# A change to a kernel

A Trainium2 kernel in Tile. Each change is traced through the code before it is run; then its result is given, and at the end why.

## The inputs

From the reference program:

~~~python
D_MODEL = 2048
BATCH = 1
SEQ = 512
DEPTH = 1
CHUNK = 64
PLE_DIM = 256
EPS = 1e-6
ATT_HEAD_DIM = 64
ATT_WIDTH = D_MODEL // 2
ATT_HEADS = ATT_WIDTH // ATT_HEAD_DIM
BAND_CHUNKS = 9
MAX_REL_DIST = 256
GLA_HEADS = 4
GLA_WIDTH = D_MODEL // 2
GLA_DV = GLA_WIDTH // GLA_HEADS
GLA_KEY_WIDTH = GLA_WIDTH // 2
GLA_DK = GLA_KEY_WIDTH // GLA_HEADS
GLA_GATE_RANK = 16
GLA_GATE_TAU = 16.0
MIX_WIDTH = ATT_WIDTH + GLA_WIDTH
IN_SPLITS = (ATT_WIDTH, ATT_WIDTH, ATT_WIDTH,
             GLA_KEY_WIDTH, GLA_KEY_WIDTH,
             GLA_WIDTH, GLA_WIDTH,
             GLA_GATE_RANK)
IN_PROJ_WIDTH = sum(IN_SPLITS)
D_FF = 5632
CONV_WIDTH = 3
kernel_name = "hybrid_chunked_attn_gla_convffn_ple"
_drawn_inputs = setup_inputs
def setup_inputs(seed: int = 0) -> dict:
    key = jax.random.key(seed)
    ks = jax.random.split(key, 20)
    f32 = jnp.float32
    def nrm(k, shape, scale):
        return jax.random.normal(k, shape, f32) * scale
    def gain(k, shape):
        return 1.0 + 0.05 * jax.random.normal(k, shape, f32)
    return {
        "x": nrm(ks[0], (BATCH, SEQ, D_MODEL), 1.0),
        "p": nrm(ks[1], (DEPTH, BATCH, SEQ, PLE_DIM), 1.0),
        "norm_mix_w": gain(ks[2], (DEPTH, D_MODEL)),
        "w_in": nrm(ks[3], (DEPTH, D_MODEL, IN_PROJ_WIDTH), D_MODEL ** -0.5),
        "att_rel_bias": nrm(ks[4], (DEPTH, ATT_HEADS, 2 * MAX_REL_DIST + 1), 0.3),
        "w_gla_gate_up": nrm(ks[5], (DEPTH, GLA_GATE_RANK, GLA_KEY_WIDTH), GLA_GATE_RANK ** -0.5),
        "b_gla_gate": nrm(ks[6], (DEPTH, GLA_KEY_WIDTH), 0.5),
        "gla_norm_w": gain(ks[7], (DEPTH, GLA_DV)),
        "w_out": nrm(ks[8], (DEPTH, MIX_WIDTH, D_MODEL), MIX_WIDTH ** -0.5),
        "norm_ffn_w": gain(ks[9], (DEPTH, D_MODEL)),
        "w_ffn_up": nrm(ks[10], (DEPTH, D_MODEL, 2 * D_FF), D_MODEL ** -0.5),
        "w_ffn_conv": nrm(ks[11], (DEPTH, CONV_WIDTH, 2 * D_FF), CONV_WIDTH ** -0.5),
        "b_ffn_conv": nrm(ks[12], (DEPTH, 2 * D_FF), 0.02),
        "w_ffn_down": nrm(ks[13], (DEPTH, D_FF, D_MODEL), D_FF ** -0.5),
        "norm_ple_w": gain(ks[14], (DEPTH, D_MODEL)),
        "w_ple_gate": nrm(ks[15], (DEPTH, D_MODEL, D_MODEL), D_MODEL ** -0.5),
        "w_ple_proj": nrm(ks[16], (DEPTH, PLE_DIM, D_MODEL), PLE_DIM ** -0.5),
        "final_norm_w": gain(ks[17], (D_MODEL,)),
    }
def setup_inputs(seed=0):
    import zlib
    import numpy as np
    out = dict(_drawn_inputs(seed))
    spreads = {}
    factors = {'gla_norm_w': 2.707, 'b_ffn_conv': 4.21, 'norm_ple_w': 21.289, 'att_rel_bias': 3.219}
    for name, (base, spread) in spreads.items():
        noise = np.random.default_rng([zlib.crc32(name.encode()), seed]).standard_normal(out[name].shape)
        drawn = base * np.exp(spread * noise) if base else spread * noise
        out[name] = __import__('jax').numpy.asarray(drawn.astype(out[name].dtype))
    for name, factor in factors.items():
        out[name] = (out[name] * factor).astype(out[name].dtype)
    return out
~~~

## The kernel

This version passes the check below. Parts that the changes do not touch are left out, as marked.

~~~python
from contextlib import ExitStack
import concourse.bass as bass
import concourse.tile as tile
from concourse import mybir
from concourse.masks import make_identity
from concourse._compat import with_exitstack
F32 = mybir.dt.float32
F32R = mybir.dt.float32r
I32 = mybir.dt.int32
AF = mybir.ActivationFunctionType
ALU = mybir.AluOpType
P = 128
T = 512
D = 2048
KD = D // P
CHUNK = 64
NCH = T // CHUNK
TT = T // P
# ... lines 19 to 37 left out
def encoder_block(ctx: ExitStack, tc: tile.TileContext, A, out):
    nc = tc.nc
    PSUM = bass.MemoryType.PSUM
    cp = ctx.enter_context(tc.tile_pool(name="const", bufs=1))
    tp = ctx.enter_context(tc.tile_pool(name="tmp", bufs=1))
    pg = ctx.enter_context(tc.tile_pool(name="pages", bufs=1))
    dp = ctx.enter_context(tc.tile_pool(name="dram", bufs=1, space=bass.MemoryType.DRAM))
    hp = ctx.enter_context(tc.tile_pool(name="h", bufs=1))
    pp_ = ctx.enter_context(tc.tile_pool(name="banks", bufs=1, space=PSUM, reuse_waits="tile"))
# ... lines 47 to 57 left out
    vec, act, ten = InOrder(nc.vector), InOrder(nc.scalar), InOrder(nc.tensor)
    syn, pool = InOrder(nc.sync), InOrder(nc.gpsimd)
    def in_order(on, loads=False):
        for e in (vec, act, ten):
            e.on = on
        syn.on = pool.on = loads
# ... lines 64 to 70 left out
    for t in range(4):
        pp_.tile([P, T], F32, tag=f"b{t}", name="unused")
    pw = pp_.tile([P, T], F32, tag="b4", name="pw")
# ... lines 74 to 77 left out
    rtok = cp.tile([P, TT], F32, name="rtok")
# ... lines 79 to 81 left out
    def use_rings(new):
# ... lines 83 to 101 left out
    def token_roots(dst):
# ... lines 103 to 134 left out
    def store_pair(xd, k, a, b, t=None):
        t = (page("x", "tp") if t is None else t).rearrange("p (o t) -> p o t", o=4)
        a0, a1, b0, b1 = a[:, 0:256], a[:, 256:512], b[:, 0:256], b[:, 256:512]
# ... lines 138 to 142 left out
        vec.tensor_tensor(ops["N1"], a0, a1, ALU.subtract)
        store("N1")
        vec.tensor_tensor(ops["T3"], b1, a1, ALU.subtract)
        store("T3")
        vec.scalar_tensor_tensor(ops["N2"], ops["N1"], -1.0, b1, ALU.mult, ALU.subtract)
# ... lines 148 to 161 left out
    def aux_bank(name):
        nbank[0] += 1
        return pp_.tile([P, T], F32, tag=aux_tags[nbank[0] % len(aux_tags)], name=name)
    class Stage:
        def __init__(self, name, units, kb, xd, weights, after, sums, edge, last=PLAIN, begin=None, begin_at=0,
                     chained=False, pace=None, late=(), single=False, ends=(None, None)):
# ... lines 168 to 197 left out
        def split(self, op, g, body=True, tails=(0, 1)):
            w = self.n[g] * 256
            t = self.x[op, g]
            raw = t[:, 1, :w]
# ... lines 202 to 313 left out
    def prep_high(i, own=None):
# ... lines 315 to 332 left out
        raw = unit.w[key]
# ... lines 334 to 337 left out
    def prep_low(p):
        if p:
            unit, key, hi, lo, raw = p
            vec.tensor_tensor(lo, raw, hi.bitcast(F32), ALU.subtract)
            used(unit, key)
    banks = [f"b{i}" for i in range(3)]
    def bank(name):
        tag = banks.pop(0)
        return tag, pp_.tile([P, T], F32, tag=tag, name=name)
    def product(unit, prod, at=None, between=None):
# ... lines 348 to 365 left out
    def collect(unit, prod):
# ... lines 367 to 376 left out
        quarter, sign = {"P1": ("C11", 1), "P2": ("C11", 1), "P6": ("C12", 1), "P5": ("C22", -1),
# ... lines 378 to 380 left out
        if quarter not in unit.have:
# ... lines 382 to 401 left out
    def squares(unit, at, c=slice(0, T)):
# ... lines 403 to 408 left out
        def add(s):
            if (unit, s) in sqt:
                vec.tensor_tensor(acc[:, c], acc[:, c], sqt[unit, s], ALU.add)
        return [(at + i, k, lambda f=f, s=s: f(s)) for i, k, f, s in ((0, 2, square, 0), (1, 1, add, 0), (1, 2, square, 1),
                                                                      (2, 1, add, 1))]
# ... lines 414 to 418 left out
    def last_quarter(nxt, col):
        def quarter(unit, name):
            m, s, h = unit.u, int(name[1]) - 1, int(name[2]) - 1
            c = slice(256 * h, 256 * h + 256)
            a0, a1, b0, b1 = (unit.o[:, i // 2, 256 * (i % 2):256 * (i % 2) + 256] for i in range(4))
            if name == "C11":
                t = page("x", "tp").rearrange("p (o t) -> p o t", o=4)
                nxt().tail[unit.last] = dict(R11=a0, R21=b0, R22=b1, N1=t[:, 0, :], T3=t[:, 1, :], N2=t[:, 2, :], T4=t[:, 3, :])
            t = nxt().tail[unit.last]
            def add():
                vec.tensor_tensor(unit.xs[:, s, c], unit.o[:, s, c], unit.xs[:, s, c], ALU.add)
            def scale():
                act.activation(unit.o[:, s, c], unit.xs[:, s, c], AF.Copy, scale=col[:, m + 8 * s:m + 8 * s + 1])
            def parts():
                if name == "C12":
                    vec.tensor_tensor(t["N1"], a0, a1, ALU.subtract)
                    vec.scalar_tensor_tensor(t["N2"], t["N1"], -1.0, b1, ALU.mult, ALU.subtract)
                    vec.tensor_tensor(t["T3"], b1, a1, ALU.subtract)
                if name == "C21":
                    vec.scalar_tensor_tensor(t["T4"], t["N2"], -1.0, b0, ALU.mult, ALU.subtract)
            agenda[now[0] + 1] += [(1, add), (2, scale)]
            agenda[now[0] + 2].append((1, parts))
        return quarter
# ... lines 442 to 448 left out
    def grow(unit):
        nc.gpsimd.dma_start(streams[1][unit.u], unit.o, accum_op=ALU.add)
# ... lines 451 to 453 left out
    held = {}
    def after_up(unit):
# ... lines 456 to 459 left out
        def tap(s, j):
# ... lines 461 to 464 left out
            else:
                d = 2 - j
                vec.scalar_tensor_tensor(c[:, d:], u[:, :T - d], cw[:, blk, j:j + 1], c[:, d:], ALU.mult, ALU.add)
# ... lines 468 to 485 left out
    def after_gate(unit):
        o, xs = unit.o, unit.xs
        return [(0, 1, lambda: vec.tensor_tensor(o, o, rb2, ALU.mult)),
                (0, 2, lambda: act.activation(o, o, AF.Sigmoid)),
                (1, 1, lambda: vec.tensor_tensor(o, o, unit.pp, ALU.mult)),
                (2, 1, lambda: vec.tensor_tensor(xs, xs, o, ALU.add)),
# ... lines 492 to 494 left out
    stages = [Stage("wo", list(range(8)), 8, mixd, blk2(A["w_out"]), after_norm(streams[1], h2d, nffn), "s3", "dma", ends=("memory", None),
                    begin=lambda u: load_x(streams[0], u), begin_at=10, chained=True)]
    order, f0, slots = [], 0, {}
    for ci, n in enumerate(CHUNKS):
        for k in range(n // 2):
            for second in range(2):
                f = f0 + k + second * n // 2
                order.append(f)
                slots[f] = (ci, k, second)
        f0 += n
    stages.append(Stage("up", order, 8, h2d, lambda f, q: A["w_up"][f + FB * (q[1] == "2"), int(q[2]) - 1], after_up,
                        "dma", "dma", ends=("memory", None), chained=True, pace=(22, 5.8), late={-FB: -1, -3: 2, -2: 6, -1: 12}))
    stages[0].quarter = last_quarter(lambda: stages[3], nffn)
    for u in stages[1].units:
        u.slot = slots[u.u]
# ... lines 510 to 533 left out
    def attend(unit):
# ... lines 535 to 540 left out
        def load_e():
            for s in range(2):
                nc.sync.dma_start(bias[0][:, s, :], A["bias"][2 * b + s])
        def mask():
            vec.memset(bias[0][0:64, :, T - CHUNK:T], NEG)
        def load_v():
            M["V"] = tile_("va", T).rearrange("p (k v) -> p k v", k=TT)
            nc.sync.dma_start(M["V"], vad[b])
# ... lines 549 to 557 left out
        def low():
            for s in range(2):
                a, z = slice(s * 64, s * 64 + 64), slice(64 - s * 64, 128 - s * 64)
                vec.scalar_tensor_tensor(M["Q", s][z], o[a, 0, :], 0.125, M["Q", s][a].bitcast(F32), ALU.mult, ALU.subtract)
                vec.tensor_tensor(M["Kl", s][a], o[a, 1, :], M["Kh", s][a].bitcast(F32), ALU.subtract)
# ... lines 563 to 575 left out
        def soft(h):
            t, at = (tile_("scb", 768) if h == 1 else tile_("sc", 1024)), 0
            for s in range(2):
                for i, qt in enumerate(TILES[h]):
                    n = P * (qt + 1)
                    sc = M["sc", s, qt] = t[:, at:at + n]
                    mx = M["mx", s, qt] = tile_("mx", 4, bufs=8)
                    at += n
                    vec.tensor_tensor_reduce(sc, M["psc", s, h][:, 256 * i:256 * i + n], bias[0][:, s, T - n:T], 1.0, -3.0e38,
                                             ALU.add, ALU.max, mx[:, 0:1])
# ... lines 586 to 606 left out
        def values(h):
            if h == 0:
                M["y"] = pp_.tile([P, T], F32, tag="b3", name="py")
            for i, qt in enumerate(TILES[h]):
                for kt in range(qt + 1):
                    for s in range(2):
                        o = (2 * i + kt) * P
                        ten.matmul(M["y"][s * 64:(s + 1) * 64, qt * P:(qt + 1) * P], M["V"][:, kt, s * 64:(s + 1) * 64],
# ... lines 615 to 620 left out
        if b % 2:
            items.append((12, 1, lambda: store_pair(mixd, b // 2, ypair[0][:, 0, :], ypair[0][:, 1, :])))
# ... lines 623 to 633 left out
            vec.tensor_tensor(unit.o, unit.o, M["on"], ALU.mult)
# ... lines 635 to 641 left out
    def front_weights(u, q):
        j = ({"1": u, "2": 8 + u}[q[1]] if u < 8 else 24 + 2 * (u - 8) + (q[1] == "2") if u < 12 else
             {"1": 20, "2": 16}[q[1]] + u - 12)
        return A["w_blk"][j, int(q[2]) - 1]
# ... lines 646 to 648 left out
    embed = Stage("pp", [0, 1, 2, 3], 8, None, lambda u, q: A["w_ple_proj"][u], lambda u: [], "dma", "dma", single=True)
    for u in embed.units:
        u.order, u.uses, u.made = ("PP",), dict(L11=1), set()
    for ci, n in enumerate(CHUNKS):
        stages.append(Stage(f"dn{ci}", list(range(8)), n // 2, gd[ci], blk2(A[f"w_dn{ci}"]),
# ... lines 654 to 656 left out
    stages.append(Stage("pg", list(range(8)), 8, h3d, blk2(A["w_ple_gate"]), after_gate, "dma", "dma", last=HALVES, ends=("memory", None),
# ... lines 658 to 660 left out
    stages[4].quarter = last_quarter(lambda: stages[7], nple)
# ... lines 662 to 667 left out
    for st in stages:
        for group in st.groups:
# ... lines 670 to 673 left out
            need = [[(u, name) for name in (NEEDS[u.sums] if u.stage is not embed else ("L11",))] for u in group]
# ... lines 675 to 678 left out
    for unit, at in ((front.units[13], 1), (front.units[14], -2)):
        place(base[unit] + at)
# ... lines 681 to 684 left out
    for st in stages[2:]:
        for at in (3, *range(16, 7 * len(st.units) - 14, 21)):
            place(base[st.units[0]] + at)
    agenda = [[] for _ in range(len(steps) + 60)]
    now = [0]
    for a, b in zip(stages[2:], stages[3:]):
        i0 = base[a.units[-1]]
        for n, p in enumerate(PLAIN):
            op = PRODUCTS[p][1]
            for g in range(2):
# ... lines 695 to 697 left out
                at = 2 * n + (11 if g else 8)
                k = 3
                if g and b.chained and op in ("R21", "T4"):
                    at, k = max(at, 15), 0 if op == "R21" else 3
                if b.chained and op == "N1":
                    at = 17 + g
                agenda[i0 + start].append((0, lambda b=b, op=op, g=g: b.load(op, g)))
                agenda[i0 + at].append((k, lambda b=b, op=op, g=g: b.split(op, g)))
    i0 = base[front.units[-1]]
    for op, loads, splits, tail in (("R11", (1, 1), ((4, 9), (4, 9)), (8, 1)), ("R21", (6, 6), ((9, 3), (9, 3)), (10, 1)),
                                    ("N2", (11, 7), ((14, 3), (10, 3)), (12, 1)), ("N1", (7, 8), ((12, 3), (13, 3)), (14, 1)),
                                    ("T3", (9, 10), ((14, 3), (15, 3)), (16, 3)), ("R22", (11, 12), ((16, 3), (17, 3)), (18, 3)),
                                    ("T4", (13, 14), ((18, 3), (19, 3)), (20, 3))):
        for g in range(2):
            agenda[i0 + loads[g]].append((0, lambda op=op, g=g: wo.load(op, g)))
            agenda[i0 + splits[g][0]].append((splits[g][1], lambda op=op, g=g: wo.split(op, g, True, (0,) if g else ())))
        agenda[i0 + tail[0]].append((tail[1], lambda op=op: wo.split(op, 1, False, (1,))))
    def embedding_load(raw):
        nc.sync.dma_start(raw.rearrange("p (k t) -> p k t", k=2), A["p"].rearrange("k p t -> p k t"))
        return raw
    def embedding_split(raw):
        t = xtile("N2", 0, "ps")
        ps_[:] = [t[:, 0], t[:, 1]]
        act.activation(ps_[0], raw, AF.Copy)
        vec.tensor_tensor(ps_[1], raw, ps_[0].bitcast(F32), ALU.subtract)
    raws = {}
    agenda[i0 + 2].append((0, lambda: raws.update(p=embedding_load(pg.tile([P, 1024], F32, tag="u0", name="pT")))))
    agenda[i0 + 6].append((1, lambda: embedding_split(raws["p"])))
    def attention_done():
        actx.close()
        late.append(ctx.enter_context(tc.tile_pool(name="late", bufs=1, side="right", reuse_waits="tile")))
        use_rings(BACK_RINGS)
        banks.append("b3")
        free.extend(("r6", "r7", "r8"))
        issue()
        nc.sync.dma_start(cw, A["conv"])
    def more_banks():
        aux_tags[:] = ["b6", "b7"]
        banks.extend(("b4", "b5"))
# ... lines 737 to 739 left out
    for u in front.units[12:]:
        agenda[base[u] + 6].append((1, lambda u=u: scale_gate(u)))
    for i, f in enumerate(sum_chores(summed[:4])):
        agenda[11 + 5 * i].append((0, f))
    for i, f in enumerate(sum_chores(summed[4:])):
        agenda[base[stages[3].units[2]] + 5 * i].append((0, f))
    agenda[base[front.units[11]] + 7 + 12].append((5, attention_done))
    agenda[base[wo.units[0]]].append((0, more_banks))
    for st in stages:
        for group in st.groups:
            for n, u in enumerate(group):
                if st.begin:
# ... lines 752 to 756 left out
                    agenda[base[u] + n + wait].append((0, lambda u=u: u.stage.begin(u)))
    EARLY = {-10: (-3, "R21", 1), -7: (-2, "N2", 0), -6: (-1, "N2", 1)}
# ... lines 759 to 770 left out
    def spare(name):
        tag = free.pop(0)
# ... lines 773 to 778 left out
    def add_gated(unit, s, c):
        o, xs = unit.o[:, s, c], unit.xs[:, s, c]
        vec.tensor_tensor(o, o, unit.pp[:, s, c], ALU.mult)
        vec.tensor_tensor(xs, xs, o, ALU.add)
# ... lines 783 to 786 left out
    for n in range(2):
        agenda[end + 2].append((0, lambda n=n: reload(n)))
    agenda[end + 7].append((0, lambda: reload(2)))
    def gate_times(u):
        o, xs = u.o[:, 0, lo_half], u.xs[:, 0, lo_half]
        vec.tensor_tensor(o, o, u.pp[:, 0, lo_half], ALU.mult)
        vec.tensor_tensor(xs, xs, o, ALU.add)
# ... lines 794 to 796 left out
    def add_square(u, s, c):
        vec.tensor_tensor(acc[:, c], acc[:, c], sq_page[u][:, s, c], ALU.add)
    for n in range(2):
        u = stages[-1].units[n - 2]
        at = end + 4 + n
        agenda[at].append((1, lambda u=u: vec.tensor_tensor(u.o[:, 0, lo_half], u.o[:, 0, lo_half], rb[:, lo_half], ALU.mult)))
        agenda[at + 1].append((2, lambda u=u: act.activation(u.o[:, 0, lo_half], u.o[:, 0, lo_half], AF.Sigmoid)))
        agenda[at + 2].append((1, lambda u=u: gate_times(u)))
        agenda[end + 9].append((2, lambda u=u: square_first(u)))
# ... lines 806 to 811 left out
    def rstd_begin(ms):
        n = ms.shape[1]
        w = tp.tile([P, 4 * TT], F32, tag="tok", name="tok", bufs=2)
        vec.tensor_scalar(w[:, 0:n], ms, 1.0 / D, EPS, ALU.mult, ALU.add)
        act.activation(w[:, n:2 * n], w[:, 0:n], AF.Sqrt)
        return w[:, :4 * n]
    def rstd_end(w):
# ... lines 819 to 821 left out
        vec.tensor_tensor(t, y, y, ALU.mult)
        vec.scalar_tensor_tensor(t, t, -0.5, a, ALU.mult, ALU.mult)
        vec.scalar_tensor_tensor(r, t, 1.5, y, ALU.add, ALU.mult)
        return r
    norm = {}
    def norm_step(i):
        if i == 11:
            norm["ms"] = mean_square(slice(0, T))
        elif i == 12:
            norm["dg"] = tp.tile([P, T], F32, tag="dg", name="dg")
            r = rstd_end(norm["w"])
            for t in range(TT):
                vec.tensor_scalar(norm["dg"][:, t * P:(t + 1) * P], ident, r[:, t:t + 1], None, ALU.mult)
        elif i == 13:
            norm["pb"] = psum_aux("pb")
            ten.matmul(norm["pb"], ones, norm["dg"], start=True, stop=True)
        elif i == 14:
            act.activation(rb, norm["pb"], AF.Copy)
# ... lines 840 to 849 stand in the diff
    def value_load(v, p, j, parts=1):
        raw = V[v]["raw"][p, j] = page("wr", f"wv{v}_{p}{j}_r")
        src = value_page(v, "L21" if p == "P7" else PRODUCTS[p][0], j)
        for i in range(parts):
            c = slice(1024 // parts * i, 1024 // parts * (i + 1))
            syn.dma_start(raw[:, c], src[:, c])
    def sum_load(v, j):
        raw = gt(f"e{j}", 1024) if v == "g" else pg.tile([P, 1024], F32, tag=SUM_TAGS[j], name=f"wva_s{j}")
        V[v]["sum"][j] = raw
        syn.dma_start(raw, value_page(v, "L21", j))
    def sum_more(v, p, j, name):
# ... lines 861 to 870 stand in the diff
                    between()
                c = slice(1024 // parts * i, 1024 // parts * (i + 1))
                act.activation(hi[:, c], raw[:, c], AF.Copy)
                vec.tensor_tensor(lo[:, c], raw[:, c], hi[:, c].bitcast(F32), ALU.subtract)
    def value_step(n):
        if n + 4 < len(vpages) and vpages[n + 4][1] in ("P1", "P2", "P4"):
            value_load(*vpages[n + 4])
        value_split(n + 2)
        for f in plan.get(n, ()):
            f()
        v, prod, j = vpages[n]
        op, b = PRODUCTS[prod][1], PRODUCTS[prod][2] if prod != "P4" else "D"
        if b not in V[v]["banks"]:
            V[v]["banks"][b] = [pp_.tile([P, T], F32, tag=f"b{t}", name=f"v{v}{b}") for t in VALUE_BANKS[v + b]]
        fresh = prod in ("P1", "P2", "P4", "P5")
        hi, lo = V[v]["tiles"].pop((prod, j))
        for i in range(2):
            k = 2 * j + i
            x = front.piece(op, k)
            wh, wl = hi[:, i * T:(i + 1) * T], lo[:, i * T:(i + 1) * T]
            for t in range(2):
                acc2 = V[v]["banks"][b][t]
# ... lines 893 to 898 left out
    def value_slot(v, quarter):
        if (v, quarter) == ("g", "C11"):
            t = gt("t9", 1024)
            return [t[:, 0:T], t[:, T:2 * T]]
        if (v, quarter) == ("a", "C11"):
            return [gt("t8"), gt("S", 768)[:, :T]]
        if (v, quarter) == ("a", "C21"):
            t = gt("t9", 1024)
            return [t[:, 0:T], t[:, T:2 * T]]
        tag = {"C12": "r6", "C22": "u1", "C21": "c0"}[quarter]
        t = pg.tile([P, 2, T], F32, tag=tag, name=f"v{v}{quarter}")
        return [t[:, 0], t[:, 1]]
    def collect_first(v, quarter, b, sign=1):
        dst = V[v]["slots"][quarter] = value_slot(v, quarter)
        for i in range(2):
            act.activation(dst[i], V[v]["banks"][b][i], AF.Copy, scale=float(sign))
    def collect_more(v, quarter, b):
        for d, a in zip(V[v]["slots"][quarter], V[v]["banks"][b]):
            vec.tensor_tensor(d, d, a, ALU.add if quarter[1] == "1" else ALU.subtract)
    def value_scale(v, quarter):
        for i, d in enumerate(V[v]["slots"][quarter]):
            t = 2 * (int(quarter[2]) - 1) + i
            act.activation(d, d, AF.Copy, scale=rtok[:, t:t + 1])
    def value_out(v, quarter, i, on):
        c, t = int(quarter[1]) - 1, 2 * (int(quarter[2]) - 1) + i
        d = V[v]["slots"][quarter][i]
        if v == "g":
# ... lines 926 to 933 stand in the diff
    nc.gpsimd.memset(shim, 0.0)
    sums, minus = shim[:, 0:2 * TT], shim[:, 16:16 + KD // 2]
    xa.append(ctx.enter_context(tc.tile_pool(name="xa", bufs=1, side="right")))
    gctx = ExitStack()
    gp = gctx.enter_context(tc.tile_pool(name="gla", bufs=1, side="right"))
    def gt(tag, cols=T, dt=F32):
        return gp.tile([P, cols], dt, tag=tag, name="g_" + tag)
    causal = gp.tile([P, P], I32, name="causal")
    nc.gpsimd.memset(causal, 1)
    nc.gpsimd.affine_select(causal, causal, pattern=[[1, P]], compare_op=ALU.is_ge, fill=0, base=0, channel_multiplier=-1)
    ones_r = gp.tile([P, P], F32R, name="ones_r")
    dec = [gp.tile([P, 4 * NCH + TT], F32, name=f"dec{h}") for h in range(4)]
    G = {}
    for tag, cols_ in (("t9", 1024), ("t8", T), ("S", 768), *((f"e{i}", 1024) for i in range(4))):
        gt(tag, cols_)
    def gate_loads():
        t = G["raw"] = gt("e2", 1024)
        pool.memset(t[96:P, 0:T], 0.0)
        for i in range(3):
            syn.dma_start(t[32 * i:32 * i + 32, 0:T], A["gate_up"])
        syn.dma_start(t[:, T:T + 256], A["w_gate"])
# ... lines 955 to 961 stand in the diff
        vec.tensor_tensor(up2[64:96], upr[64:96], up2[64:96].bitcast(F32), ALU.subtract)
        for g in (glh, gls):
            act.activation(g[:, 512:608], ident[:, 0:96], AF.Copy, scale=0.0)
        gl3 = gl.rearrange("p (k r) -> p k r", r=16)
        g3 = glh[:, :512].rearrange("p (k r) -> p k r", r=32)
        s3 = gls[:, :512].rearrange("p (k r) -> p k r", r=32)
        both = G["raw"][:, 768:896].rearrange("p (k r) -> p k r", r=16)
        vec.tensor_tensor(both, gl3[:, 0:8], gl3[:, 8:16], ALU.add)
        for dst, src in ((g3, gl3), (s3[:, 0:8], both)):
            act.activation(dst[:, :, 0:16], src, AF.Copy)
            vec.tensor_tensor(dst[:, :, 16:32], src, dst[:, :, 0:16].bitcast(F32), ALU.subtract)
        act.activation(s3[:, 8:16], g3[:, 0:8].bitcast(F32), AF.Copy, scale=-1.0)
    held_tiles = {}
    def operand(op, g):
        if (op, g) not in held_tiles:
            held_tiles[op, g] = xtile(op, g, f"in_{op}{g}")
        return held_tiles[op, g]
    def x_load(kt, c):
        syn.dma_start(xslot(kt, "")[:, c], A["x"][kt][:, c])
    def split_weighted(dst, c, src, kt):
        col = nmix[:, kt:kt + 1]
        act.activation(dst[:, 0, c], src, AF.Copy, scale=col)
        vec.scalar_tensor_tensor(dst[:, 1, c], src, col, dst[:, 0, c].bitcast(F32), ALU.mult, ALU.subtract)
# ... lines 985 to 988 left out
    def right(k, half):
        t, o = operand(("R21", "N2")[k // 4], k // 2 % 2), k % 2 * 512
# ... lines 991 to 997 left out
    def differences(k, names):
# ... lines 999 to 1001 left out
        for name in names:
            if name == "N1":
                vec.tensor_tensor(n1, n1, t3, ALU.subtract)
            elif name == "T3":
                vec.scalar_tensor_tensor(t3, b[:, 256:512], plus, t3, ALU.mult, ALU.subtract)
            elif name == "N2":
                if k == 0:
                    mixed_page.append(gt("e3", 1024))
                mixed[k] = (mixed_page[0][:, 0:T] if k == 0 else mixed_page[0][:, T:2 * T] if k == 1 else gt("t8") if k == 2 else
                            gt("S", 768)[:, 0:T] if k == 3 else acc if k == 6 else rb if k == 7 else
                            tp.tile([P, T], F32, tag="sq" if k == 4 else "dg", name="mixed"))
                vec.scalar_tensor_tensor(mixed[k][:, 256:512], b[:, 256:512], neg, n1, ALU.mult, ALU.subtract)
            else:
                vec.scalar_tensor_tensor(mixed[k][:, 0:256], b[:, 0:256], neg, mixed[k][:, 256:512], ALU.mult, ALU.subtract)
    def spread_differences(k, *names):
        t = operand(*H_TAGS[k])
        at = [("N1", "T3", "T4", "N2").index(n) for n in names]
        src = xslot(k, "") if at[0] < 2 else mixed[k]
        o, w = 512 * (at[0] // 2), min(at) % 2 * 256
        w = slice(w, w + 256 * len(at))
        c = slice(o + w.start, o + w.stop)
        act.activation(t[:, 0, c], src[:, w], AF.Copy)
        vec.tensor_tensor(t[:, 1, c], src[:, w], t[:, 0, c].bitcast(F32), ALU.subtract)
        for i, name in zip(at, names):
# ... lines 1026 to 1028 left out
    def token_load(i):
        tokens[i] = page("wr", f"tokens{i}")
        syn.dma_start(tokens[i], A["xt"][i])
    def token_square(i):
        t = tokens.pop(i)
        act.activation(t, t, AF.Square, accum_out=sums[:, i:i + 1])
    def token_store():
        pool.dma_start(rootd.rearrange("t p -> p t"), rtok)
    def token_spread():
        syn.dma_start(rb, rootd.rearrange("t p -> (t p)")[None, :].broadcast_to([P, T]))
    def gate_rank():
        plr = G["plr"] = pp_.tile([P, T], F32, tag="b4", name="plr")
        for half, terms in enumerate(((("R11", "glh", 0), ("R21", "glh", 8)), (("R22", "gls", 0), ("T3", "gls", 8)))):
            c = slice(256 * half, 256 * half + 256)
            for op, g, at in terms:
                for k in range(8):
                    w = G[g][:, 32 * (at + k):32 * (at + k) + P]
                    for i in range(2):
                        ten.matmul(plr[:, c], w, front.piece(op, k)[:, i], start=at == k == i == 0,
                                   stop=at == 8 and k == 7 and i == 1)
    def gate_low():
        lr, lf = tp.tile([P, T], F32R, tag="sq", name="lr"), tp.tile([P, T], F32, tag="dg", name="lf")[0:32]
        G["lr"] = lr
        vec.tensor_tensor(lf, G["plr"][0:32, :], rb[0:32, :], ALU.mult)
        act.activation(lr[0:32], lf, AF.Copy)
        act.activation(lr[64:96], lf, AF.Copy)
        act.activation(lr[96:P], rb[96:P], AF.Copy, scale=0.0)
        vec.tensor_tensor(lr[32:64], lf, lr[0:32].bitcast(F32), ALU.subtract)
        reset = G["reset"] = gt("t8")
        pool.memset(reset, 1.0)
# ... lines 1059 to 1065 stand in the diff
            t = gt(f"e{h}", 1024)
            e = G["e", h] = t[:, 0:T]
            G["m", h] = t[:, T:2 * T]
            act.activation(e, G["pz", h], AF.Abs, bias=bgate[:, h:h + 1])
    def gate_min(hs):
        for h in hs:
            vec.tensor_scalar(G["m", h], G["pz", h], bgate[:, h:h + 1], 0.0, ALU.add, ALU.min)
    def gate_exp(hs):
        for h in hs:
            act.activation(G["e", h], G["e", h], AF.Exp, scale=-1.0)
    def gate_ln(hs):
        for h in hs:
            act.activation(G["e", h], G["e", h], AF.Ln, bias=1.0)
    def gate_sum(hs):
        for h in hs:
            vec.tensor_tensor(G["m", h], G["m", h], G["e", h], ALU.subtract)
    def gate_scan(hs):
        for h in hs:
            vec.tensor_tensor_scan(G["e", h], G["reset"], G["m", h], 0.0, ALU.mult, ALU.add)
    def gate_decay(hs):
        for h in hs:
            e = G["e", h]
            last = e.rearrange("p (c j) -> p c j", j=CHUNK)[:, :, CHUNK - 1:CHUNK]
            act.activation(dec[h][:, 0:NCH].rearrange("p (c j) -> p c j", j=1), last, AF.Exp, scale=1.0 / TAU)
            act.activation(G["m", h], e, AF.Exp, scale=1.0 / TAU)
            act.activation(e, e, AF.Exp, scale=-1.0 / TAU)
    def gate_small(hs):
        for h in hs:
            d = dec[h]
            part = lambda i, n=NCH: d[:, i * NCH:i * NCH + n].rearrange("p (t c) -> p t c", c=2 if n == NCH else 1)
            de, to_end, pair = part(0), part(1), part(4, TT)
            vec.tensor_tensor(pair, de[:, :, 0:1], de[:, :, 1:2], ALU.mult)
            vec.tensor_copy(to_end[:, :, 0:1], pair)
            vec.tensor_copy(to_end[:, :, 1:2], de[:, :, 1:2])
    def linear(unit):
        h = unit.u - 12
        k, q = unit.o[:, 0], unit.o[:, 1]
        en, eb, d = G["e", h], G["m", h], dec[h]
# ... lines 1104 to 1108 left out
        def load_v():
            both = gt("t9", 1024)
            M["V"] = [both[:, i * T:i * T + T].rearrange("p (t v) -> p t v", t=2) for i in range(2)]
            for i in range(2):
                tc.keep_in_program_order(nc.sync.dma_start(M["V"][i], vgd[h][:, 2 * i:2 * i + 2]))
        def scale():
            vec.tensor_tensor(unit.o, unit.o, rb2, ALU.mult)
        def keys():
            vec.tensor_tensor(en, k, en, ALU.mult)
            M["kd"] = gt("t8")
# ... lines 1119 to 1123 left out
        def turn():
# ... lines 1125 to 1130 left out
            for t in range(TT):
                e0, o0 = t * P, t * P + CHUNK
                ten.matmul(pat[0:CHUNK, o0:o0 + CHUNK], k[:, e0:e0 + CHUNK], eb[:, o0:o0 + CHUNK], start=True, stop=True)
        def mask():
            vec.copy_predicated(G["attn"].rearrange("p (t j) -> p t j", j=P), causal[:, None, :].broadcast_to([P, TT, P]),
                                M["pat"].rearrange("p (t j) -> p t j", j=P))
        def turned():
            act.activation(G["kT"], M["pkt"], AF.Copy)
        def from_start():
            vec.tensor_tensor(pairs_(eb)[:, :, 1], pairs_(eb)[:, :, 1], half(0, 0), ALU.mult)
        def updates():
            two = [psum_aux("pu") for _ in range(2)]
            M["pu"] = [two[0][:, 0:256], two[0][:, 256:512], two[1][:, 0:256]]
            for t in range(TT - 1):
                ten.matmul(M["pu"][t], G["kT"][:, token(t)], M["V"][t // 2][:, t % 2], start=True, stop=True)
        def states():
            S = gt("S", 768)
            M["S"] = [None] + [S[:, 256 * t:256 * t + 256] for t in range(3)]
            vec.tensor_copy(M["S"][1], M["pu"][0])
            for t in range(1, TT - 1):
                vec.scalar_tensor_tensor(M["S"][t + 1], M["S"][t], d[:, 4 * NCH + t:4 * NCH + t + 1], M["pu"][t], ALU.mult, ALU.add)
        def outputs():
            M["po"] = [psum_aux("po") for _ in range(2)]
            for v in range(2):
                for t in range(TT):
                    c = slice(v * P, v * P + P)
                    ten.matmul(M["po"][v][:, token(t)], M["V"][t // 2][:, t % 2, c], G["attn"][:, token(t)], start=True, stop=t == 0)
                    if t > 0:
                        ten.matmul(M["po"][v][:, token(t)], M["S"][t][:, c], eb[:, token(t)], start=False, stop=True)
        def out_squares():
            M["s2"] = gt("t8")
# ... lines 1162 to 1164 left out
            else:
                o = gt(f"e{h // 2}", 1024)
# ... lines 1167 to 1172 left out
        def square_sum():
            vec.tensor_tensor(M["s2"], M["s2"], M["sq"], ALU.add)
        def square_high():
            act.activation(G["s"][:, 0], M["s2"], AF.Copy)
        def square_low():
            s = G["s"]
            vec.tensor_tensor(s[:, 1], M["s2"], s[:, 0].bitcast(F32), ALU.subtract)
        def mean():
            M["ms"] = psum_aux("msw")
            for i in range(2):
                ten.matmul(M["ms"], ones_r, G["s"][:, i], start=i == 0, stop=i == 1)
        def root_low():
            M["a"] = acc
            vec.tensor_scalar(M["a"], M["ms"], 1.0 / 256, EPS, ALU.mult, ALU.add)
# ... lines 1187 to 1190 left out
        def root_end():
# ... lines 1192 to 1194 left out
            vec.scalar_tensor_tensor(rg, t, 1.5, rg, ALU.add, ALU.mult)
# ... lines 1196 to 1204 left out
    def linear_pages():
        t = pg.tile([P, 2, T], F32, tag="r7", name="attn_kT")
        G["attn"], G["kT"] = t[:, 0], t[:, 1]
        nc.gpsimd.memset(G["attn"], 0.0)
        G["s"] = pg.tile([P, 2, T], F32R, tag="r6", name="squares")
    def at_page(n, *fs):
        plan.setdefault(n, []).extend(fs)
    def give(tag):
        free.append(tag)
# ... lines 1214 to 1218 left out
    for n, *fs in (
            (0, (left, 2), (left, 3), (x_load, 4, lo_tokens), (x_load, 5, lo_tokens)),
            (1, (x_rest, 0)), (2, (left, 4), (left, 5), (x_load, 6, lo_tokens), (x_load, 7, lo_tokens)), (3, (x_rest, 1), (weigh_left, 0)),
            (4, (x_rest, 2), (left, 6), (left, 7), (differences, 0, ("N1", "N2", "T4")), (weigh_left, 1)),
            (5, (x_rest, 3), (right, 0, 0), (right, 1, 0), (spread_differences, 0, "T4", "N2")),
            (6, (x_rest, 4), (differences, 1, ("N1", "N2", "T4")), (weigh_left, 2)),
            (7, (x_rest, 5), (right, 2, 0), (right, 3, 0), (spread_differences, 1, "T4", "N2")),
            (8, (x_rest, 6), (differences, 2, ("N1", "N2", "T4")), (weigh_left, 3)),
            (9, (x_rest, 7), (right, 4, 0), (right, 5, 0), (spread_differences, 2, "T4"), (sum_load, "g", 0)),
            (10, (right, 6, 0), (right, 7, 0), (differences, 3, ("N1", "N2")), (weigh_left, 4), (sum_load, "g", 1)),
            (11, (differences, 3, ("T4",)), (differences, 4, ("N1", "N2")), (weigh_left, 5)),
            (12, (spread_differences, 3, "T4"), (differences, 4, ("T4",)), (weigh_left, 6), (sum_load, "g", 2),
             (sum_more, "g", "P5", 0, "L22")),
            (13, (collect_first, "g", "C11", "B"), (spread_differences, 4, "T4"), (differences, 5, ("N1", "N2")), (weigh_left, 7),
             (sum_more, "g", "P5", 1, "L22")),
            (14, (differences, 5, ("T4",)), (differences, 6, ("N1",)), (sum_load, "g", 3)),
            (15, (spread_differences, 5, "T4"), (differences, 6, ("N2", "T4")), (sum_more, "g", "P5", 2, "L22")),
            (16, (spread_differences, 6, "T4"), (differences, 7, ("N1", "N2", "T4")), (token_load, 0)),
            (17, (spread_differences, 7, "T4"), (spread_differences, 2, "N2"), (spread_differences, 3, "N2"),
# ... lines 1238 to 1284 stand in the diff
    value_load("g", "P1", 0, 2)
    x_load(1, lo_tokens)
    value_load("a", "P1", 0)
    x_load(2, lo_tokens)
    x_load(3, lo_tokens)
    value_load("g", "P1", 1)
    value_split(0, 2, lambda: left(0))
    left(1)
    value_split(1)
    value_load("a", "P1", 1)
    for n in range(len(vpages)):
        if n == len(vpages) - 1:
            prep(0)
            prep(1)
        value_step(n)
    in_order(True)
    for quarter, h in (("C21", 0), ("C22", 1)):
        collect_more("a", quarter, "A")
        agenda[1 + h].append((9, lambda quarter=quarter: value_scale("a", quarter)))
# ... lines 1304 to 1309 stand in the diff
        att.append(actx.enter_context(tc.tile_pool(name="att", bufs=1, side="right", reuse_waits="tile")))
    def first_bias():
        bias.append(pg.tile([P, 2, T], F32, tag="r7", name="bias"))
        for s in range(2):
            nc.sync.dma_start(bias[0][:, s, :], A["bias"][s])
    agenda[base[front.units[4]] + 9].append((0, first_bias))
    agenda[base[front.units[4]] + 12].append((0, open_attention))
    use_rings(FRONT_RINGS)
    for i, (unit, prod) in enumerate(steps[:-4]):
        st = unit.stage
        now[0] = i
        todo = sorted(agenda[i], key=lambda x: x[0])
        for k, f in todo:
            if k == 0:
                f()
        behind = i == base[front.units[6]]
        if not behind:
            coming = prep_high(i + 2) if i < len(steps) - 5 else None
# ... lines 1328 to 1351 left out
        if st is stages[-1] and unit.last is not None:
            if prod == "P4" and unit is units[-2]:
                times_norm(unit, 1, lo_half)
        elif prod == unit.order[-1]:
# ... lines 1356 to 1360 left out
            for at, k, f in st.after(unit):
                agenda[begin + at].append((k, f))
# ... lines 1363 to 1371 left out
    def root_begin(ms):
        w = tp.tile([P, 4 * TT], F32, tag="tok", name="tok", bufs=2)
        a, y, t, r = (w[:, 2 * q:2 * q + 2] for q in range(4))
        act.activation(y, ms, AF.Sqrt, scale=1.0 / D, bias=epst)
        vec.tensor_scalar(a, ms, 1.0 / D, EPS, ALU.mult, ALU.add)
        return a, y, t, r
    def root_end(c, a, y, t, r):
# ... lines 1379 to 1381 left out
        vec.scalar_tensor_tensor(r, t, 1.5, y, ALU.add, ALU.mult)
# ... lines 1383 to 1430 left out
    product(u6, "P5")
# ... lines 1432 to 1436 left out
    collect(u6, "P5")
    product(u7, "P5")
# ... lines 1439 to 1442 left out
    collect(u7, "P5")
    product(u6, "P3", 8, lambda: ms.update(lo=sums_by_token([acc[:, lo]])))
# ... lines 1445 to 1449 left out
    collect(u6, "P3")
    product(u7, "P3", 8, lambda: rs.update(lo=spread(d0)))
# ... lines 1452 to 1454 left out
    collect(u7, "P3")
# ... lines 1456 to 1487 left out
def _layout(x, p, norm_mix_w, w_in, att_rel_bias, w_gla_gate_up, b_gla_gate, gla_norm_w,
# ... lines 1489 to 1494 left out
    a = {
        "x": c(x[0].T).reshape(KD, P, T),
        "xt": c(x[0].reshape(TT, P, 2, D // 2).transpose(0, 2, 1, 3)).reshape(2 * TT, P, D // 2),
# ... lines 1498 to 1500 left out
        "gate_up": np.concatenate([w_gla_gate_up[0], w_gla_gate_up[0]], axis=0),
# ... lines 1502 to 1505 left out
        "w_out": _blocks(w_out[0].reshape(8, 2, P, D).transpose(1, 0, 2, 3).reshape(D, D)),
# ... lines 1507 to 1519 left out
def kernel(**inputs):
# ... lines 1521 to 1525 left out
    A = {}
    for n, a in arrays.items():
        A[n] = nc.dram_tensor("in_" + n, a.shape, mybir.dt.from_np(a.dtype), kind="ExternalInput").ap()
    out = nc.dram_tensor("out_0", (KD, P, T), F32, kind="ExternalOutput").ap()
    with tile.TileContext(nc) as tc:
        encoder_block(tc, A, out)
# ... lines 1532 to 1545 left out
    return np.ascontiguousarray(y.reshape(D, T).T).reshape(1, T, D)
~~~

## The check

Each version is built for the chip and then run in the instruction-level simulator with its race detector on. The run must end, and the outputs must be finite and agree with the reference within bounds. A version can fail by a data race, a semaphore race, a deadlock, NaN or inf, wrong values, a read of memory that it has not written, or a refusal by the build. The simulator fills memory that was never written with NaN and refuses most reads of bytes that still belong to an earlier tile. Tile gives a tile its slot at its first write; tiles of one tag take their slots in the order in which the code first writes them, while other ready work may be reordered; a deadlock over slots is found when the kernel is built.

## Change 1, to the kernel above

~~~diff
--- before.py
+++ after.py
@@ -840,10 +840,10 @@
     def norm_root():
         norm["w"] = rstd_begin(norm["ms"])
     plan = {}
-    VALUE_STEPS = ("gP2", "aP2", "gP4", "gP5", "gP6", "aP4", "gP3", "gP7", "aP5", "aP6", "aP3", "aP7")
-    VALUE_BANKS = {"gA": (0, 1), "aA": (2, 3), "gB": (4, 5), "aB": (6, 7), "gD": (4, 5), "gC": (6, 7), "aD": (4, 5), "aC": (6, 7)}
+    VALUE_STEPS = ("gP2", "aP2", "gP4", "gP5", "gP6", "gP3", "gP7", "aP4", "aP5", "aP6", "aP3", "aP7")
+    VALUE_BANKS = {"gA": (0, 1), "aA": (2, 3), "gB": (4, 5), "aB": (6, 7), "gD": (4, 5), "gC": (6, 7), "aD": (6, 7), "aC": (4, 5)}
     vpages = [(v, "P1", j) for j in range(4) for v in "ga"] + [(s[0], s[1:], j) for s in VALUE_STEPS for j in range(4)]
-    V = {v: dict(raw={}, sum={}, tiles={}, banks={}, slots={}) for v in "ga"}
+    V = {v: dict(raw={}, sum={}, l22={}, tiles={}, banks={}, slots={}) for v in "ga"}
     SUM_TAGS = ("r4", "r5", "r7", "u0")
     def value_page(v, name, j):
         return A["w_v_" + v][int(name[1]) - 1, 4 * (int(name[2]) - 1) + j]
@@ -861,10 +861,18 @@
         raw = V[v]["raw"][p, j] if p == "P7" else V[v]["sum"][j]
         V[v]["raw"][p, j] = raw
         pool.dma_start(raw, value_page(v, name, j), accum_op=ALU.add)
+    def sum_right(j):
+        s = V["a"]["raw"]["P5", j] = V["a"]["sum"][j]
+        vec.tensor_tensor(s, s, V["a"]["l22"][j], ALU.add)
+    def sum_third(j):
+        r = V["a"]["raw"]["P7", j] = V["a"]["l22"].pop(j)
+        vec.tensor_tensor(r, V["a"]["sum"][j], r, ALU.subtract)
     def value_split(n, parts=1, between=None):
         if n < len(vpages):
             v, p, j = vpages[n]
             raw = V[v]["raw"].pop((p, j))
+            if (v, p) == ("a", "P4"):
+                V[v]["l22"][j] = raw
             hi, lo = V[v]["tiles"][p, j] = weight_pages(72 if n < len(vpages) - 2 else 24)
             for i in range(parts):
                 if i:
@@ -926,8 +934,7 @@
             on.dma_start(vgd[2 * c:2 * c + 2, :, t].rearrange("h p v -> p h v"), d.rearrange("p (h v) -> p h v", h=2))
         else:
             on.dma_start(vad[4 * c:4 * c + 4, :, t].rearrange("b p v -> p b v"), d.rearrange("p (b v) -> p b v", b=4))
-    def value_done(v, quarter):
-        value_scale(v, quarter)
+    def value_store(v, quarter):
         for i in range(2):
             value_out(v, quarter, i, pool)
     shim = ctx.enter_context(tc.tile_pool(name="shim", bufs=1, side="right")).tile([P, 112], F32, tag="shim", name="shim")
@@ -955,7 +962,7 @@
     def gate_weights():
         act.activation(ones_r, ones, AF.Copy)
         upr, gl = G["raw"][:, 0:T], G["raw"][:, T:T + 256]
-        up2, glh, gls = (gt(tag, 1024, F32R) for tag in ("e0", "e1", "e3"))
+        up2, glh, gls = (gt(tag, 1024, F32R) for tag in ("e3", "e1", "e0"))
         G.update(up2=up2, glh=glh, gls=gls)
         up2 = up2[:, 0:T]
         act.activation(up2, upr, AF.Copy)
@@ -1059,7 +1066,7 @@
         pool.memset(reset.rearrange("p (c j) -> p c j", j=CHUNK)[:, :, 0:1], 0.0)
     def gate_up(hs):
         for h in hs:
-            pz = G["pz", h] = pp_.tile([P, T], F32, tag=("b5", "b4", "b0", "b1")[h], name="pz")
+            pz = G["pz", h] = pp_.tile([P, T], F32, tag=("b0", "b1", "b6", "b7")[h], name="pz")
             ten.matmul(pz, G["up2"][:, h * P:(h + 1) * P], G["lr"], start=True, stop=True)
     def gate_abs(hs):
         for h in hs:
@@ -1238,47 +1245,47 @@
              (sum_more, "g", "P5", 3, "L22"), (token_load, 1)),
             (18, (collect_first, "a", "C11", "B"), (spread_differences, 0, "N1"), (spread_differences, 1, "N1"), (token_load, 2),
              (token_square, 0)),
-            (19, (spread_differences, 2, "N1"), (spread_differences, 3, "N1"), (token_load, 3), (token_square, 1),
+            (19, (spread_differences, 2, "N1"), (spread_differences, 3, "N1"), (token_square, 1), (token_load, 3),
              (sum_more, "g", "P6", 0, "L11")),
-            (20, (spread_differences, 4, "N1"), (spread_differences, 5, "N1"), (token_load, 4), (token_square, 2),
-             (sum_more, "g", "P6", 1, "L11")),
+            (20, (spread_differences, 4, "N1"), (spread_differences, 5, "N1"), (collect_more, "a", "C11", "A"), (token_square, 2),
+             (token_load, 4), (sum_more, "g", "P6", 1, "L11")),
             (21, (spread_differences, 6, "N1"), (spread_differences, 7, "N1"), (spread_differences, 4, "N2"), (token_load, 5),
-             (token_square, 3), (sum_more, "g", "P6", 2, "L11")),
-            (22, (collect_more, "g", "C11", "A"), (spread_differences, 5, "N2"), (token_load, 6), (token_square, 4),
-             (sum_more, "g", "P6", 3, "L11")),
-            (23, (spread_differences, 6, "N2"), (spread_differences, 7, "N2"), (right, 7, 1), (token_load, 7), (token_square, 5),
+             (sum_more, "g", "P6", 2, "L11")),
+            (22, (spread_differences, 5, "N2"), (collect_more, "g", "C11", "A"), (token_square, 3), (sum_more, "g", "P6", 3, "L11")),
+            (23, (spread_differences, 6, "N2"), (spread_differences, 7, "N2"), (right, 7, 1), (token_square, 4), (token_load, 6),
              (sum_more, "g", "P3", 0, "L12")),
-            (24, (differences, 7, ("T3",)), (right, 6, 1), (differences, 6, ("T3",)), (token_square, 6), (sum_more, "g", "P3", 1, "L12")),
-            (25, (spread_differences, 7, "T3"), (spread_differences, 6, "T3"), (right, 0, 1), (differences, 0, ("T3",)), (token_square, 7),
-             (sum_more, "g", "P3", 2, "L12")),
-            (26, (collect_first, "g", "C21", "D", -1), (token_roots, rtok), (spread_differences, 0, "T3"), (right, 3, 1),
-             (sum_more, "g", "P3", 3, "L12")),
-            (27, (collect_more, "a", "C11", "A"), (differences, 3, ("T3",)), (token_store,)),
-            (28, (spread_differences, 3, "T3"), (right, 1, 1), (differences, 1, ("T3",)), (use_rings, {"wr": ("r3", "r0", "r1", "r2")}),
+            (24, (differences, 7, ("T3",)), (right, 0, 1), (differences, 0, ("T3",)), (token_square, 5), (token_load, 7),
+             (sum_more, "g", "P3", 1, "L12")),
+            (25, (spread_differences, 7, "T3"), (spread_differences, 0, "T3"), (right, 6, 1), (sum_more, "g", "P3", 2, "L12"),
              (value_load, "g", "P7", 0)),
-            (29, (collect_first, "g", "C22", "C", -1), (value_done, "g", "C11"), (spread_differences, 1, "T3"), (right, 2, 1),
-             (differences, 2, ("T3",)), (value_load, "g", "P7", 1)),
-            (30, (value_done, "a", "C11"), (collect_first, "g", "C12", "A"), (spread_differences, 2, "T3"), (right, 4, 1),
-             (differences, 4, ("T3",)), (token_spread,), (value_load, "g", "P7", 2), (sum_load, "a", 0)),
-            (31, (spread_differences, 4, "T3"), (right, 5, 1), (differences, 5, ("T3",)), (value_load, "g", "P7", 3),
-             (sum_more, "g", "P7", 0, "L11"), (sum_load, "a", 1)),
-            (32, (spread_differences, 5, "T3"), (gate_loads,), (sum_more, "g", "P7", 1, "L11"), (sum_load, "a", 2)),
-            (33, (sum_more, "g", "P7", 2, "L11"), (sum_load, "a", 3), (sum_more, "a", "P5", 0, "L22")),
-            (34, (collect_first, "a", "C21", "D", -1), (sum_more, "g", "P7", 3, "L11"), (sum_more, "a", "P5", 1, "L22")),
-            (35, (sum_more, "a", "P5", 2, "L22")), (36, (gate_weights,), (sum_more, "a", "P5", 3, "L22")),
-            (37, (collect_more, "g", "C12", "C")), (38, (gate_rank,), (value_done, "g", "C12")),
-            (40, (gate_low,)), (41, (collect_more, "g", "C21", "A"), (collect_more, "g", "C22", "A")),
-            (42, (gate_up, (0, 1, 2, 3)), (value_done, "g", "C21"), (value_done, "g", "C22")),
-            (44, (gate_abs, (0, 1)), (gate_min, (0, 1))), (45, (gate_abs, (2, 3)), (gate_min, (2, 3))), (46, (gate_exp, (0, 1, 2, 3))),
-            (47, (collect_first, "a", "C22", "C", -1), (gate_ln, (0, 1, 2, 3))), (48, (gate_sum, (0, 1)), (gate_scan, (0,))),
-            (49, (collect_first, "a", "C12", "A"), (gate_sum, (2, 3)), (gate_scan, (1,))), (50, (gate_scan, (2,)), (gate_decay, (0,))),
-            (51, (gate_scan, (3,)), (gate_decay, (1,))), (52, (gate_decay, (2,))), (53, (collect_more, "a", "C12", "C"), (gate_decay, (3,))),
-            (54, (value_done, "a", "C12"), (gate_small, (0, 1, 2, 3)), (linear_pages,)),
-            *((40 + j, (value_load, "a", "P7", j)) for j in range(4)),
-            *((43 + j + (j > 2), (sum_more, "a", "P7", j, "L11")) for j in range(4)),
-            *((39 + j, (sum_more, "a", "P6", j, "L11")) for j in range(4)),
-            *((43 + j, (sum_more, "a", "P3", j, "L12")) for j in range(4)),
-            *((n, (give, tag)) for n, tag in ((47, "r4"), (48, "r5"), (51, "r3"), (52, "r0"), (53, "r1"), (54, "r2")))):
+            (26, (collect_first, "g", "C21", "D", -1), (differences, 6, ("T3",)), (right, 1, 1), (token_square, 6),
+             (use_rings, {"wr": ("r3", "r2", "r0", "r1")}), (value_load, "g", "P7", 1), (sum_more, "g", "P3", 3, "L12")),
+            (27, (spread_differences, 6, "T3"), (right, 2, 1), (token_square, 7), (value_load, "g", "P7", 2), (sum_more, "g", "P7", 0, "L11")),
+            (28, (collect_first, "g", "C22", "C", -1), (right, 3, 1), (right, 4, 1), (right, 5, 1), (value_load, "g", "P7", 3),
+             (sum_more, "g", "P7", 1, "L11")),
+            (29, (token_roots, rtok), (differences, 3, ("T3",)), (differences, 1, ("T3",)), (sum_more, "g", "P7", 2, "L11")),
+            (30, (spread_differences, 3, "T3"), (spread_differences, 1, "T3"), (differences, 2, ("T3",)), (sum_more, "g", "P7", 3, "L11"),
+             (token_store,), (gate_loads,)),
+            (31, (collect_first, "g", "C12", "A"), (value_scale, "g", "C11"), (spread_differences, 2, "T3"), (differences, 4, ("T3",)),
+             (differences, 5, ("T3",)), (sum_load, "a", 0)),
+            (32, (value_scale, "a", "C11"), (spread_differences, 4, "T3"), (spread_differences, 5, "T3"), (sum_load, "a", 1)),
+            (33, (collect_more, "g", "C12", "C"), (value_store, "g", "C11"), (token_spread,), (sum_load, "a", 2)),
+            (34, (gate_weights,), (value_store, "a", "C11"), (sum_load, "a", 3)), (35, (value_scale, "g", "C12"), (sum_right, 0)),
+            (36, (gate_rank,), (value_store, "g", "C12"), (sum_right, 1)),
+            (37, (collect_more, "g", "C21", "A"), (collect_more, "g", "C22", "A"), (sum_right, 2)),
+            (38, (value_scale, "g", "C21"), (value_scale, "g", "C22"), (gate_low,), (sum_right, 3)), (39, (sum_more, "a", "P6", 0, "L11")),
+            (40, (gate_up, (0, 1)), (sum_more, "a", "P6", 1, "L11"), (value_store, "g", "C21"), (value_store, "g", "C22")),
+            (41, (collect_first, "a", "C21", "D", -1), (sum_more, "a", "P6", 2, "L11")),
+            (42, (gate_abs, (0, 1)), (gate_min, (0, 1)), (gate_up, (2, 3)), (sum_third, 0), (sum_more, "a", "P6", 3, "L11")),
+            (43, (sum_third, 1), (sum_more, "a", "P3", 0, "L12")),
+            (44, (gate_abs, (2, 3)), (gate_min, (2, 3)), (sum_third, 2), (sum_more, "a", "P3", 1, "L12")),
+            (45, (collect_first, "a", "C22", "C", -1), (sum_third, 3), (sum_more, "a", "P3", 2, "L12")),
+            (46, (gate_exp, (0, 1, 2, 3)), (sum_more, "a", "P3", 3, "L12")), (47, (gate_ln, (0, 1, 2, 3)), (gate_sum, (0,))),
+            (48, (gate_scan, (0,)), (gate_sum, (1,))), (49, (collect_first, "a", "C12", "A"), (gate_scan, (1,)), (gate_decay, (0,))),
+            (50, (gate_sum, (2, 3)), (gate_decay, (1,))), (51, (gate_scan, (2,))), (52, (gate_scan, (3,))),
+            (53, (collect_more, "a", "C12", "C"),), (54, (gate_small, (0, 1)), (value_scale, "a", "C12")),
+            (55, (value_store, "a", "C12"), (linear_pages,)),
+            *((n, (give, tag)) for n, tag in ((47, "r4"), (48, "r5"), (51, "r1"), (52, "r3"), (53, "r2"), (54, "r0")))):
         at_page(n, *(lambda f=f, a=a: f(*a) for f, *a in fs))
     in_order(True, True)
     vec.tensor_scalar(minus, nmix[:, KD // 2:], -1.0, None, ALU.mult)
@@ -1304,6 +1311,9 @@
         for i in range(2):
             agenda[3 + h].append((0, lambda quarter=quarter, i=i: value_out("a", quarter, i, nc.sync)))
     aux_tags[:] = ["b4", "b5", "b6", "b7"]
+    for h, at in ((2, 5), (3, 11)):
+        agenda[at].append((2, lambda h=h: gate_decay((h,))))
+        agenda[at + 1].append((1, lambda h=h: gate_small((h,))))
     actx = ExitStack()
     def open_attention():
         gctx.close()
~~~

### Trace

1. The diff in order.
 - `VALUE_STEPS` moves aP4 behind gP7. `VALUE_BANKS` swaps aD to (6,7) and aC to (4,5). `V` gains `l22`.
 - `sum_right` and `sum_third` are new. `value_split` records the raw page of aP4.
 - `value_done` becomes `value_scale` plus `value_store`.
 - `up2` and `gls` exchange e0 and e3. The `pz` banks become b0, b1, b6, b7.
 - The plan from page 19 on is retimed, with the wr ring set at 26 and new give times.
 - `gate_decay` and `gate_small` for heads 2 and 3 move into `agenda` 5/6 and 11/12.

2. Page numbers. P1 takes 0-7, gP2 8-11, aP2 12-15, gP4 16-19, gP5 20-23, gP6 24-27, gP3 28-31, gP7 32-35, aP4 36-39, aP5 40-43, aP6 44-47, aP3 48-51, aP7 52-55. `value_step(n)` splits page n+2 first, then runs the plan, then issues the matmuls of page n.

3. Who writes `l22[j]` before its first read? Page 36 is loaded at 32 by `value_load(*vpages[n + 4])` and split at 34, where `V[v]["l22"][j] = raw` runs. `(sum_right, 0)` stands at 35. The last trip splits 39 at 37 and has `sum_right(3)` at 38. Sum pages load at 31 to 34, before these reads. The keys `raw["P5", j]` are set at 35-38 and popped at 38-41; for j=3, 38 against 41. Every pop finds its key.

4. Is the algebra of `sum_third` right? Old P7 was L21 plus an accumulated L11. The new sum holds L21+L22 after `sum_right`, and gains L11 from `sum_more "P6"` at 39-42. `sum_third` at 42-45 subtracts L22, giving L21+L11. L12 arrives at 43, 44, 45, 46, each one step after the matching third. For j=0: P6 at 39, third at 42, P3 at 43. For j=3: 42, 45, 46. The value matches up to fp32 rounding. That aP4's left operand is L22 depends on a `PRODUCTS` table left out; the standard product and the old `sum_more(..., "L22")` fit it.

5. Do accumulations overtake splits? aP5 j splits at 38+j and P6 j is issued at 39+j. aP6 splits at 42+j and P3 j at 43+j. aP3 splits at 46+j, after P3 j. aP7 splits at 50+j, with keys set at 42+j. For g, gP6 splits at 22+j and P3 accumulates at 23+j; gP3 splits at 26+j. gP7 loads at 25-28, gains L11 at 27-30, splits at 30-33. The Trainium skill's DMA page warns that an accumulating DMA must be ordered against any other access to its bytes; here the tile accesses are tracked, so both the vector reads and the DMA carry waits. The pool queue's waits all point to earlier vector work, so no cycle forms.

6. Wr ring pages. The new ring is r3, r2, r0, r1 from 26: P7 1, 2, 3 take r3, r2, r0, then aP4 takes r1, r3, r2, r0. The gives are r1 at 51, r3 at 52, r2 at 53, r0 at 54, each one step after the aP7 split at 50-53. This agrees, provided the ring starts afresh in the left-out `use_rings`. No other wr page is requested between 35 and 53, because `value_load "a","P7"` is gone. The P7 pages split at 30-33, ahead of the aP4 loads into r1 at 32 and r3 at 33 if P7 0 is in r1; otherwise the DMA merely waits.

7. Token pages. Loads 0-7 stand at 16,17,18,19,20,21,23,24 and squares at 18,19,20,22,23,24,26,27. All eight precede `token_roots` at 29. With a ring as short as three, load 6 at 23 needs square 3 at 22, and load 7 at 24 needs square 4 at 23. These are satisfied. First scaling is at 31, after the roots. `token_store` at 30 precedes `token_spread` at 33, and `gate_low` reads `rb` at 38.

8. Are right operands ready for the earlier gP3 and gP7? `right(k,1)` is at 23 (7), 24 (0), 25 (6), 26 (1), 27 (2), 28 (3,4,5); if gP3 reads R22, page 28 starts after all of them. T3 spreads are 25 (7,0), 27 (6), 30 (3,1), 31 (2), 32 (4,5). Page 32 uses k=0,1, page 34 uses 4,5. Each `differences(k, T3)` precedes its spread. `gate_rank` at 36 follows everything.

9. PSUM banks.
 - gC is taken at C22 by 28, before page 28 adds P3; C12 collects A at 31 and C at 33, before aD writes b6,b7 at 36.
 - gA is collected for C21/C22 at 37, after gP7 ends at 35; `pz` 0,1 take b0,b1 at 40.
 - plr is in b4 at 36, read at 38; aC first writes b4,b5 at page 40. gD left b4,b5 at 26.
 - aD is collected at 41, `pz` 2,3 take b6,b7 at 42 and are read at 44.
 - aC is taken at 45 for C22 and at 53 for C12, with P3 on 48-51. aA is taken for C12 at 49, before page 52 adds P7.
 Each old reader stands earlier in the queues.

10. Gate tiles. `gate_loads` takes e2 at 30; gP3 j=2 split at 28. `gate_weights` at 34 takes e3, e1, e0, free since 29. `gate_abs (0,1)` at 42 rewrites e0 and e1, whose `gls` and `glh` were last read at 36. `gate_up (2,3)` at 42 still reads `up2` in e3, and `gate_abs (2,3)` replaces e3 only at 44. With `up2` left in e0 this would have cycled; the exchange closes it.

11. Output slots. t8 is stored at 34 before the reset memset at 38. t9 is stored at 33 before a C21 at 41. r6 is stored at 36 before a C12 at 49. u1 and c0 are stored at 40, and u1 is rewritten at 45. `linear_pages` at 55 follows the r6 store and the last r7 split at 48.

12. Can c0 at 26 or u1 at 28 cycle? `collect_first` writes them on the in-order ACT queue, and T3 spreads of x6 (27) and x3 (30) come later than before relative to C21 and C22. If c0 held x6, or u1 held x3, ACT would wait for itself. The `xslot` mapping is left out, so this remains open; printed lines show no such assignment.

13. Decay. Heads 0,1 run at 49, 50 after scans at 48, 49, small at 54. Scans 2,3 finish at 51, 52; the agenda runs decay 2 at 5, small at 6, decay 3 at 11, small at 12. `linear` takes `h = unit.u - 12`, and the third and fourth front units of seven products each end later. Their e2, e3 tiles are not reused: `gt(f"e{h // 2}")` reaches only e0 and e1. Sum 0 precedes scan 0, and sums 2,3 at 50 precede scans. The order is complete.

14. Legality. The new vector operations are an F32 SBUF add and a subtract over equal pages, in place elementwise, with no new tile and hence no space growth.

15. Weighing. The riskiest new access is `sum_third` writing aP4's page while L12 accumulation is close; `(sum_third, 0)` at 42 ahead of P3 at 43 closes it. The slot order around c0 and u1 is the residual risk. The forecast is a pass, with deadlock the likeliest alternative.

Verdict before the run: it passes the check (chance of passing: 80 in 100).

### Result

The version passed the check. It also gave the right result on a Trainium2 chip.

## Why change 1 passed

A near version deadlocked:

~~~text
DeadlockException: Deadlock detected!
Tile attn_kT_1570 (needed by I-1571, InstMemset from kernel.py::1215) is waiting for a slot of tag 'r7' of pool 'pages' (bufs=1); all of that tag's slots are held by wva_s2_1048.
Tile l11_1414 (needed by I-1415, InstDMACopy from kernel.py::53) is waiting for a slot of tag 'r4' of pool 'pages' (bufs=1); all of that tag's slots are held by wva_s0_1001.
Tile vaD_1185 (needed by I-1187, InstMatmult from kernel.py::53) is waiting for a slot of tag 'b4' of pool 'banks' (bufs=1); all of that tag's slots are held by plr_1117.
If the tiles on a line above must be live at the same time, raise bufs= for their tag or give some of them another tag.
[cut]
~~~

From that version to this one:

~~~diff
--- before.py
+++ after.py
@@ -842,5 +842,5 @@
     plan = {}
     VALUE_STEPS = ("gP2", "aP2", "gP4", "gP5", "gP6", "gP3", "gP7", "aP4", "aP5", "aP6", "aP3", "aP7")
-    VALUE_BANKS = {"gA": (0, 1), "aA": (2, 3), "gB": (4, 5), "aB": (6, 7), "gD": (4, 5), "gC": (6, 7), "aD": (4, 5), "aC": (6, 7)}
+    VALUE_BANKS = {"gA": (0, 1), "aA": (2, 3), "gB": (4, 5), "aB": (6, 7), "gD": (4, 5), "gC": (6, 7), "aD": (6, 7), "aC": (4, 5)}
     vpages = [(v, "P1", j) for j in range(4) for v in "ga"] + [(s[0], s[1:], j) for s in VALUE_STEPS for j in range(4)]
     V = {v: dict(raw={}, sum={}, l22={}, tiles={}, banks={}, slots={}) for v in "ga"}
@@ -1067,5 +1067,5 @@
     def gate_up(hs):
         for h in hs:
-            pz = G["pz", h] = pp_.tile([P, T], F32, tag=("b0", "b1", "b4", "b5")[h], name="pz")
+            pz = G["pz", h] = pp_.tile([P, T], F32, tag=("b0", "b1", "b6", "b7")[h], name="pz")
             ten.matmul(pz, G["up2"][:, h * P:(h + 1) * P], G["lr"], start=True, stop=True)
     def gate_abs(hs):
~~~

The tightest place is bank b4 around page 36. The plan runs before the matmuls, so `gate_rank` first takes b4 for `plr`, which is read last in `gate_low`, in plan 38. With `"aD": (4, 5)`, page 36 then asks for b4 on the in-order TensorE queue. The message names this: `vaD_1185` waits for b4, held by `plr_1117`.

The rest of the cycle is likely: `gate_low`'s VectorE read stands behind the splits of pages 39 and 40, whose `weight_pages` slots need the blocked matmuls. The ring depth is not printed. The waits of `l11` on r4 and `attn_kT` on r7 are likely downstream.

`"aD": (6, 7)` keeps it right: gC was collected at 28 and 33. aC now has b4 and b5, but `fresh` first opens it in aP5 at page 40, after `gate_low`. It stays live to 53, so `pz` 2 and 3 had to move to b6 and b7, free once aD is collected at 41.

The deciding rule, one slot per tag held until its last reader, comes from the message (`bufs=1`) and the code. In the kernel before change 1 aP4 ran on pages 28 to 31 and aD was collected at 34, before `plr` at 38.

The trace in hindsight. Step 9 decided it: it gives `plr` b4 at 36 with its read at 38, aC from page 40 and aD in b6 and b7. Step 15 ranked `sum_third` and c0/u1 above that bank.

Step 5 is false: "the pool queue's waits all point to earlier vector work". `value_store` on `pool` waits for `value_scale`, an ACT `activation`, and the accumulates also follow ACT reads of `raw`.

Step 10's "this would have cycled" is a guess, not run; the printed lines show no edge from `gate_up (2,3)` back to `gate_abs (0,1)`.

Steps 4 (`PRODUCTS`), 6 (`use_rings`) and 12 (`xslot`) rested on left-out lines, as did step 13's placing of the front units. The pass settles the c0/u1 doubt, the ring and the late decays for the build and simulator.

To carry over. When a reordering of products moves an accumulator's first write, compare that page with the last read of every auxiliary tile on the same single-slot PSUM bank tag, counting plan work as issued before the page's matmuls.
